# A change to a kernel

A Trainium2 kernel in raw Bass. Each change is traced through the code before it is run; then its result is given, and at the end why.

## The inputs

From the reference program:

~~~python
D_MODEL = 1024
BATCH = 1
SEQ = 512
DEPTH = 2
ATT_HEAD_DIM = 64
ATT_DIM = D_MODEL // 2
ATT_HEADS = ATT_DIM // ATT_HEAD_DIM
Q_BLOCK = 128
CONV_DIM = D_MODEL // 2
CONV_WIDTH = 3
POOL_WINDOWS = (2, 4, 8, 16)
N_POOL_GROUPS = len(POOL_WINDOWS)
POOL_DIM = D_MODEL // 2
POOL_GROUP_DIM = POOL_DIM // N_POOL_GROUPS
N_BRANCHES = 3
BRANCH_DIM = D_MODEL // 2
IN_COLS = 3 * ATT_DIM + 3 * CONV_DIM + POOL_DIM + N_BRANCHES * D_MODEL
PEER_HEADS = 8
N_KEYS = 128
N_EXPERTS = N_KEYS * N_KEYS
PEER_QUERY_DIM = 256
PEER_HALF_DIM = PEER_QUERY_DIM // 2
PEER_TOPK = 16
PEER_TOKEN_CHUNK = 128
PLE_DIM = 256
RMS_EPS = 1e-6
kernel_name = "hybrid_stickbreak_conv_pool_peer"
_drawn_inputs = setup_inputs
def setup_inputs(seed: int = 0) -> dict:
    key = jax.random.key(seed)
    ks = jax.random.split(key, 20)
    def nrm(k, shape, scale):
        return jax.random.normal(k, shape, jnp.float32) * scale
    return {
        "x": nrm(ks[0], (BATCH, SEQ, D_MODEL), 1.0),
        "p": nrm(ks[1], (DEPTH, BATCH, SEQ, PLE_DIM), 1.0),
        "norm_mix": 1.0 + nrm(ks[2], (DEPTH, D_MODEL), 0.02),
        "w_in": nrm(ks[3], (DEPTH, D_MODEL, IN_COLS), D_MODEL ** -0.5),
        "q_norm": 1.0 + nrm(ks[4], (DEPTH, ATT_HEAD_DIM), 0.02),
        "k_norm": 1.0 + nrm(ks[5], (DEPTH, ATT_HEAD_DIM), 0.02),
        "conv_w": nrm(ks[6], (DEPTH, CONV_WIDTH, CONV_DIM), CONV_WIDTH ** -0.5),
        "pool_w": nrm(ks[7], (DEPTH, N_POOL_GROUPS, POOL_GROUP_DIM, POOL_GROUP_DIM), POOL_GROUP_DIM ** -0.5),
        "pool_scale": 1.0 + nrm(ks[8], (DEPTH, POOL_DIM), 0.02),
        "w_branch": nrm(ks[9], (DEPTH, N_BRANCHES, BRANCH_DIM, D_MODEL), BRANCH_DIM ** -0.5),
        "w_out": nrm(ks[10], (DEPTH, D_MODEL, D_MODEL), D_MODEL ** -0.5),
        "norm_ffn": 1.0 + nrm(ks[11], (DEPTH, D_MODEL), 0.02),
        "w_query": nrm(ks[12], (DEPTH, D_MODEL, PEER_HEADS * PEER_QUERY_DIM), D_MODEL ** -0.5),
        "sub_keys": nrm(ks[13], (DEPTH, PEER_HEADS, 2, N_KEYS, PEER_HALF_DIM), PEER_HALF_DIM ** -0.5),
        "expert_u": nrm(ks[14], (DEPTH, N_EXPERTS, D_MODEL), D_MODEL ** -0.5),
        "expert_v": nrm(ks[15], (DEPTH, N_EXPERTS, D_MODEL), PEER_HEADS ** -0.5),
        "norm_ple": 1.0 + nrm(ks[16], (DEPTH, D_MODEL), 0.02),
        "w_ple_gate": nrm(ks[17], (DEPTH, D_MODEL, D_MODEL), D_MODEL ** -0.5),
        "w_ple_proj": nrm(ks[18], (DEPTH, PLE_DIM, D_MODEL), PLE_DIM ** -0.5),
    }
def setup_inputs(seed=0):
    import zlib
    import numpy as np
    out = dict(_drawn_inputs(seed))
    spreads = {}
    factors = {'q_norm': 4.365, 'k_norm': 4.07, 'pool_scale': 2.696, 'norm_ple': 32.829}
    for name, (base, spread) in spreads.items():
        noise = np.random.default_rng([zlib.crc32(name.encode()), seed]).standard_normal(out[name].shape)
        drawn = base * np.exp(spread * noise) if base else spread * noise
        out[name] = __import__('jax').numpy.asarray(drawn.astype(out[name].dtype))
    for name, factor in factors.items():
        out[name] = (out[name] * factor).astype(out[name].dtype)
    return out
~~~

## The kernel

This version passes the check below. Parts that the changes do not touch are left out, as marked.

~~~python
import concourse.bass as bass
from concourse import mybir
from contextlib import ExitStack, contextmanager
P = 128
D, SEQ, DEPTH = 1024, 512, 2
DC = D // P
DH, SCALE_ROOT = 64, 8.0
NBLK = SEQ // P
PAIRS = 4
GROUPS = 4
NB = 3
HP, NK, TOPK = 16, 128, 16
PH = HP // 2
SLOTS = PH * TOPK
EPS = 1e-6
RING, RAW, AHEAD = 8, 4, 4
EG = 4
NG = NK // EG
MT = 3
M = MT * P
N_MIX = 0
N_GATE = N_MIX + 8 * PAIRS
N_BR = N_GATE + NB * DC
N_OUT = N_BR + NB * DC // 2
N_QRY = N_OUT + DC
N_U = N_QRY + HP
N_V = N_U + NK
N_PT = N_V + NK
N_PLE = N_PT + 4
T = N_PLE + DC
assert T % RING == 0 and N_U % RING == 4 and N_V % RING == 4
EARLY = 15
LAST_E = 2 * (EARLY - 1)
X_ODD = N_U + EARLY * EG
X_END = X_ODD + 12 * (EARLY - 1)
assert X_END + 7 * EG == N_PT and NG == 2 * EARLY + 2
TURNS = ((12, 8), (12, 19), (9, 29))
HOT_E, POOL_E, LOOP_E, LAST_T = 36, 100, 100, 116
V_MIX = 0
V_BR = V_MIX + 8 * PAIRS
V_OUT = V_BR + NB * DC
V_QRY = V_OUT + DC
V_PA = V_QRY + HP
V_ADD = V_PA + DC // 2
V_PB = V_ADD + DC
V_ALL = V_PB + DC // 2
A_U = NB * DC
A_PLE = A_U + NK
A_ALL = A_PLE + DC
assert V_ALL % 4 == 0
C_GAIN = 0
C_QG = C_GAIN + DEPTH * 3 * DC
C_KG = C_QG + DEPTH
C_CW = C_KG + DEPTH
C_PS = C_CW + DEPTH * GROUPS * 3
C_WIN = C_PS + DEPTH * GROUPS
C_CNT = C_WIN + GROUPS
C_EPS = C_CNT + GROUPS * 16
C_QEPS = C_EPS + 1
NVEC = C_QEPS + 1
TB = 32
NTB = M // TB
QUADS = M // 4
HOT_END = HOT_E + 4 * NTB
HALF_Q = QUADS // 2
assert TB // 4 == DC and HOT_E + 2 * NTB == EARLY * EG and HOT_END < LOOP_E
DVE_LAYER, DVE_PAIR, DVE_TURN = 197, 11, 2
LOWEST = -3.0e38
class Steps:
    def __init__(self, eng, sem, passed):
        self.eng, self.sem, self.base, self.k, self.passed = eng, sem, 0, 0, passed
    def link(self, ins, apart=False):
        self.k += 1
        ins.then_inc(self.sem, 1)
        self.eng.wait_ge(self.sem, self.base + self.k)
        if apart:
            self.eng.sem_inc(self.passed, 1)
    @contextmanager
    def loop(self, trips, per):
        base, k = self.base, self.k
        with self.eng.Fori(0, trips) as i:
            self.base, self.k = i * per + (base + k), 0
            yield i
            assert self.k == per, f"steps in this loop: {self.k}"
        self.base, self.k = base, k + trips * per
def trunk_kernel(nc, xT, stream, keys, vec, out):
    f32, f32r, u32 = mybir.dt.float32, mybir.dt.float32r, mybir.dt.uint32
    ALU, ACT, AX = mybir.AluOpType, mybir.ActivationFunctionType, mybir.AxisListType
    gate_table = nc.dram_tensor("gate_table", (NTB, P, NK * TB), f32, kind="Internal").ap()
    early = nc.dram_tensor("early", (P, NK, SEQ), f32, kind="Internal").ap()
# ... lines 91 to 93 left out
    def area(size):
        top[0] += size
        return top[0] - size
    def sb(name, off, shape, dt=f32):
        return nc.alloc_sbuf_tensor_at(name, shape, dt, offset=off)
    KB = 1024
    o_h, o_c, o_raw, o_ring, o_x = area(16 * KB), area(4 * KB), area(16 * KB), area(64 * KB), area(32 * KB)
    o_r, o_t, o_b = area(32 * KB), area(19 * KB), area(24 * KB)
# ... lines 102 to 107 left out
    negones = sb("negones", o_c + 2048, [P, P])
    tri_r = sb("tri_r", o_c + 1536, [P, P], f32r)
    ones_r = sb("ones_r", o_c + 2048, [P, P], f32r)
    iota = sb("iota", o_c + 2560, [P, NK])
    vt = sb("vt", o_c + 3072, [P, NVEC])
    tailcol = sb("tailcol", o_c + 3712, [P, 1])
    tile0 = sb("tile0", o_c + 3744, [P, 1])
    raw = [sb(f"raw{i}", o_raw + 4 * KB * i, [P, 1024]) for i in range(RAW)]
    hi = [sb(f"hi{i}", o_ring + 8 * KB * i, [P, 1024], f32r) for i in range(RING)]
    lo = [sb(f"lo{i}", o_ring + 8 * KB * i + 4 * KB, [P, 1024], f32r) for i in range(RING)]
    xh = sb("xh", o_x, [P, DC, SEQ], f32r)
    xl = sb("xl", o_x + 16 * KB, [P, DC, SEQ], f32r)
    brh = sb("brh", o_x, [P, 2, GROUPS, SEQ], f32r)
    brl = sb("brl", o_x + 16 * KB, [P, 2, GROUPS, SEQ], f32r)
    sq = sb("sq", o_t + 39 * KB, [P, 2, SEQ])
    sqs = sb("sqs", o_t + 36 * KB, [P, SEQ])
    xt = sb("xt", o_t + 4 * KB, [P, 2, SEQ])
    rs = sb("rs", o_t + 8 * KB, [P, SEQ])
    attE = sb("attE", o_r, [P, NBLK, SEQ])
    attS = sb("attS", o_r + 8 * KB, [P, NBLK, SEQ])
    attW = sb("attW", o_r, [P, NBLK, SEQ])
    attSh = sb("attSh", o_r + 16 * KB, [P, NBLK, SEQ], f32r)
    attSl = sb("attSl", o_r + 8 * KB, [P, NBLK, SEQ], f32r)
    qb = sb("qb", o_r + 24 * KB, [P, SEQ])
    kb = sb("kb", o_r + 26 * KB, [P, SEQ])
    vb = sb("vb", o_r + 28 * KB, [P, NBLK, P])
    vT = sb("vT", o_r + 30 * KB, [P, SEQ])
    qrs = sb("qrs", o_t, [P, SEQ])
    ksq = sb("ksq", o_t + 2 * KB, [P, SEQ])
    ccb = sb("ccb", o_t + 4 * KB, [P, SEQ])
    uc = sb("uc", o_t + 6 * KB, [P, 2 + SEQ])
    pw = sb("pw", o_t + 8256, [P, 5, 16 + SEQ])
    pfirst = sb("pfirst", o_t + 8256 + 10560, [P, 16])
    pv = sb("pv", o_t, [P, SEQ])
    ph = sb("ph", o_r + 30 * KB, [P, SEQ], f32r)
    pl = sb("pl", o_t + 2 * KB, [P, SEQ], f32r)
    BR = sb("BR", o_b, [P, NB, GROUPS, SEQ])
    G3 = sb("G3", o_r, [P, NB, DC, SEQ])
    mh = sb("mh", o_r + 16 * KB, [P, DC, SEQ], f32r)
    ml = sb("ml", o_r + 32 * KB, [P, DC, SEQ], f32r)
    keyh = sb("keyh", o_r, [P, HP, NK], f32r)
    keyl = sb("keyl", o_r + 8 * KB, [P, HP, NK], f32r)
    qh = sb("qh", o_r + 16 * KB, [P, 2, SEQ], f32r)
    ql = sb("ql", o_r + 20 * KB, [P, 2, SEQ], f32r)
    keyraw = sb("keyraw", o_r + 24 * KB, [P, HP, NK])
    SC = sb("SC", o_t, [P, NBLK, HP, NK])
# ... lines 154 to 170 left out
    LB = sb("LB", o_r + 24 * KB, [P, 2, 4, NK])
    RB = sb("RB", o_r + 28 * KB, [P, 2, 4, NK])
# ... lines 173 to 192 left out
    with ctx:
        bank = [ctx.enter_context(nc.psum_tensor(f"bank{i}", [P, SEQ], f32)) for i in range(8)]
        def sem(name):
            return ctx.enter_context(nc.semaphore(name))
        x_in, vec_in, keys_in, out_done = [sem("x_in0"), sem("x_in1")], sem("vec_in"), sem("keys_in"), sem("out_done")
        raw_in = [sem(f"raw_in{i}") for i in range(RAW)]
        hi_split = sem("hi_split")
        lo_split = sem("lo_split")
        tile_done = sem("tile_done")
        half_out = sem("half_out")
        vout_ready, turned_back = sem("vout_ready"), sem("turned_back")
        tail_ready, axpy_done = sem("tail_ready"), sem("axpy_done")
        h_in, vrow_in = [sem("h_in0"), sem("h_in1")], [sem(f"vrow_in{i}") for i in range(4)]
        v_out = sem("v_out")
        dve_evac = sem("dve_evac")
        act_evac = sem("act_evac")
        const_ready = sem("const_ready")
        passed = sem("passed")
        sq_ready, sq_used, root_ready = sem("sq_ready"), sem("sq_used"), sem("root_ready")
        xt_ready, xh_ready, xl_ready = sem("xt_ready"), sem("xh_ready"), sem("xl_ready")
        ple_added = sem("ple_added")
        qk_sq, qk_ssq, qk_root = sem("qk_sq"), sem("qk_ssq"), sem("qk_root")
        v_turned, v_ready = sem("v_turned"), sem("v_ready")
        z_ready, abs_ready, ln_ready, sp_ready = sem("z_ready"), sem("abs_ready"), sem("ln_ready"), sem("sp_ready")
        sp_masked, arg_ready, w_ready, w_masked = sem("sp_masked"), sem("arg_ready"), sem("w_ready"), sem("w_masked")
        sp_hi, sp_lo, signs_ready = sem("sp_hi"), sem("sp_lo"), sem("signs_ready")
        pv_ready, pv_taken = sem("pv_ready"), sem("pv_taken")
        pooled, pooled_hi, pooled_lo = sem("pooled"), sem("pooled_hi"), sem("pooled_lo")
        br_hi, br_lo, mix_ready, mix_hi, mix_lo = sem("br_hi"), sem("br_lo"), sem("mix_ready"), sem("mix_hi"), sem("mix_lo")
        keys_hi, keys_lo, qh_ready, scores_out, sc_ready = sem("keys_hi"), sem("keys_lo"), sem("qh_ready"), sem("scores_out"), sem("sc_ready")
        top_ready, ex_ready, slots_ready, turned, tabs_ready = sem("top_ready"), sem("ex_ready"), sem("slots_ready"), sem("turned"), sem("tabs_ready")
        hot_ready = sem("hot_ready")
        hot_used = sem("hot_used")
        staged = sem("staged")
        table_out = [sem("table_out0"), sem("table_out1")]
        gate_in = [sem("gate_in0"), sem("gate_in1")]
        early_in, early_out = [sem("early_in0"), sem("early_in1")], [sem("early_out0"), sem("early_out1")]
        a_ready, ah_ready, al_ready = sem("a_ready"), sem("ah_ready"), sem("al_ready")
        exp_ready, dve_step, pool_step = sem("exp_ready"), sem("dve_step"), sem("pool_step")
        block = ctx.enter_context(nc.Block())
        def apart(eng):
            eng.sem_inc(passed, 1)
        def number(l, k, i=0):
            return l * T + i * 8 + k, l * (T // RAW) + i * 2 + k // RAW
        def width(k):
            k = k % T
            return P if k < N_GATE and k % 8 == 7 else SEQ if k in (N_PT, N_PT + 1) else 1024
        @block.sync
        def _(sp):
            def load(n, at):
                for r in range(RAW):
                    sp.wait_ge(lo_split, n + (r + 1))
                    sp.dma_start(raw[r][:, :], stream[bass.ds(at + r, 1), :, :].rearrange("a p n -> (a p) n"))\
                      .then_inc(raw_in[r], 16)
# ... lines 247 to 265 left out
        def _(pool):
# ... lines 267 to 270 left out
            steps.link(pool.iota(iota[:, :], [[1, NK]], base=0, channel_multiplier=0,
                                 allow_small_or_imprecise_dtypes=True))
            steps.link(pool.iota(tailcol[:, :], [[1, 1]], base=M, channel_multiplier=1,
                                 allow_small_or_imprecise_dtypes=True))
            for r in (0, DH):
                steps.link(pool.memset(headones[r:r + DH, r:r + DH], 1.0))
            steps.link(pool.affine_select(out=ident[:, :], in_=ones[:, :], compare_op=ALU.is_equal, fill=0.0,
                                          base=0, pattern=[[-1, P]], channel_multiplier=1))
            pool.affine_select(out=negtri[:, :], in_=negones[:, :], compare_op=ALU.is_ge, fill=0.0,
                               base=0, pattern=[[-1, P]], channel_multiplier=1).then_inc(const_ready, 1)
            def keep_later(buf, sb_, done):
                d = buf[:, sb_, sb_ * P:(sb_ + 1) * P]
                pool.affine_select(out=d, in_=d, compare_op=ALU.is_gt, fill=0.0,
                                   base=0, pattern=[[1, P]], channel_multiplier=-1).then_inc(done, 1)
            with pool.Fori(0, DEPTH) as l:
                with pool.Fori(0, 2 * PAIRS) as h:
                    a = l * (8 * PAIRS) + h * 4
                    for i, s in enumerate(reversed(range(NBLK))):
                        pool.wait_ge(sp_ready, a + i + 1)
                        apart(pool)
                        keep_later(attS, s, sp_masked)
                    for i, s in enumerate(reversed(range(NBLK))):
                        pool.wait_ge(w_ready, a + i + 1)
                        apart(pool)
                        keep_later(attW, s, w_masked)
                def gather_squares(o):
                    pool.wait_ge(sq_ready, o * DC + 2)
                    pool.tensor_tensor(sqs[:, :], sq[:, 0, :], sq[:, 1, :], ALU.add).then_inc(sq_used, 2)
                    for c in range(2, DC - 1):
                        pool.wait_ge(sq_ready, o * DC + c + 1)
                        pool.wait_ge(sq_used, 2 + o * DC + c)
                        pool.tensor_tensor(sqs[:, :], sqs[:, :], sq[:, c % 2, :], ALU.add).then_inc(sq_used, 1)
                gather_squares(l * 3 + 1)
                def split(k, i=0):
                    n = l * T + i * 8 + k
                    pool.wait_ge(hi_split, n + 1)
                    pool.tensor_tensor(lo[k % RING][:, :], raw[k % RAW][:, :], hi[k % RING][:, :].bitcast(f32),
                                       ALU.subtract).then_inc(lo_split, 1)
                pool.wait_ge(lo_split, RAW + l * T + N_U + AHEAD)
                apart(pool)
                with pool.Fori(0, (POOL_E - AHEAD) // 8) as c:
                    for k in range(8):
                        split(N_U + AHEAD + k, c)
                def cells(q):
                    apart(pool)
                    pool.indirect_dma_start(hval[:, q:q + 1], None, early_cells,
                                            bass.IndirectOffsetOnAxis(tail_h[:, q:q + 1], 0)).then_inc(h_in[q // 4 % 2], 16)
                def rows(j):
                    if j >= 4:
                        pool.wait_ge(axpy_done, l * SLOTS + (j - 2))
                    apart(pool)
                    pool.indirect_dma_start(vrow[j % 4][:, :], None, stream_rows,
                                            bass.IndirectOffsetOnAxis(tail_v[:, j:j + 1], 0)).then_inc(vrow_in[j % 4], 16)
# ... lines 324 to 335 left out
        def _(act):
# ... lines 337 to 344 left out
            def split(l, k, i=0):
                n, turn = number(l, k, i)
                w = width(k)
                act.wait_ge(raw_in[k % RAW], turn * 16 + 16)
                act.wait_ge(tile_done, n + 1)
                act.activation(hi[k % RING][:, 0:w], raw[k % RAW][:, 0:w], ACT.Copy).then_inc(hi_split, 1)
            def square(l, k, c):
                if k == 0:
                    act.wait_ge(ple_added, l * DC + c + 1)
                elif k == 1:
                    act.wait_ge(dve_evac, 4 + l * V_ALL + V_OUT + c + 1)
                else:
                    act.wait_ge(dve_evac, 4 + l * V_ALL + V_ADD + c + 1)
                act.wait_ge(sq_used, (l * 3 + k) * DC + c + 1)
                act.activation(sq[:, c % 2, :], hT[:, c, :], ACT.Square).then_inc(sq_ready, 1)
            def norm(l, k):
                o = l * 3 + k
                act.wait_ge(sq_used, 2 + o * DC + DC)
                act.activation(rs[:, :], bank[6][:, :], ACT.Sqrt, scale=1.0 / D, bias=vt[:, C_EPS:C_EPS + 1])\
                   .then_inc(root_ready, 1)
                for c in range(DC):
                    act.wait_ge(xt_ready, o * DC + c + 1)
                    act.activation(xh[:, c, :], xt[:, c % 2, :], ACT.Copy).then_inc(xh_ready, 1)
            for z in range(2):
                act.wait_ge(x_in[z], 16)
# ... lines 370 to 373 left out
            act.wait_ge(const_ready, 1)
            act.activation(tri_r[:, :], negtri[:, :], ACT.Copy).then_inc(signs_ready, 1)
            act.activation(ones_r[:, :], negones[:, :], ACT.Copy).then_inc(signs_ready, 1)
            act.wait_ge(vec_in, 16)
            with act.Fori(0, DEPTH) as l:
                norm(l, 0)
                with act.Fori(0, PAIRS) as b:
                    n0 = l * T + b * 8 + RING
                    s2 = l * (2 * PAIRS) + b * 2
                    act.wait_ge(tile_done, n0 + 1)
                    act.activation(ksq[:, :], bank[0][:, :], ACT.Square).then_inc(qk_sq, 1)
                    split(l, 4, b)
                    act.wait_ge(qk_ssq, s2 + 1)
                    act.activation(qrs[:, :], bank[2][:, :], ACT.Sqrt, bias=vt[:, C_QEPS:C_QEPS + 1])\
                       .then_inc(qk_root, 1)
                    act.wait_ge(tile_done, n0 + 2)
                    act.activation(ksq[:, :], bank[1][:, :], ACT.Square).then_inc(qk_sq, 1)
                    split(l, 5, b)
                    act.wait_ge(qk_ssq, s2 + 2)
                    act.activation(ksq[:, :], bank[3][:, :], ACT.Sqrt, scale=1.0 / DH, bias=vt[:, C_EPS:C_EPS + 1])\
                       .then_inc(qk_root, 1)
                    act.preload_act_table_set("natural_log_exp_and_others")
                    split(l, 6, b)
                    for h in range(2):
                        a = (s2 + h) * 4
                        for i, s in enumerate(reversed(range(NBLK))):
                            act.wait_ge(abs_ready, a + i + 1)
                            act.activation(attE[:, s, s * P:SEQ], attE[:, s, s * P:SEQ], ACT.Exp, scale=-1.0)\
                               .then_inc(exp_ready, 1)
                        for i, s in enumerate(reversed(range(NBLK))):
                            act.wait_ge(exp_ready, a + i + 1)
                            act.activation(attE[:, s, s * P:SEQ], attE[:, s, s * P:SEQ], ACT.Ln, bias=1.0)\
                               .then_inc(ln_ready, 1)
                        for i, s in enumerate(reversed(range(NBLK))):
                            act.wait_ge(sp_masked, a + i + 1)
                            act.activation(attSh[:, s, s * P:SEQ], attS[:, s, s * P:SEQ], ACT.Copy).then_inc(sp_hi, 1)
                        split(l, 7 if h == 0 else 9, b)
                        if h:
                            act.wait_ge(pooled, l * PAIRS + b + 1)
                            act.activation(ph[:, :], pv[:, :], ACT.Copy).then_inc(pooled_hi, 1)
                        for i, s in enumerate(reversed(range(NBLK))):
                            act.wait_ge(arg_ready, a + i + 1)
                            act.activation(attW[:, s, s * P:SEQ], bank[4 + s][:, s * P:SEQ], ACT.Exp)\
                               .then_inc(w_ready, 1)
                        split(l, 8 if h == 0 else 10, b)
                    split(l, 11, b)
                act.wait_ge(dve_evac, 4 + l * V_ALL + V_BR)
                apart(act)
                with act.Fori(0, NB) as j:
                    for m in range(DC):
                        act.wait_ge(tile_done, RING + l * T + N_GATE + j * 8 + m + 1)
                        act.activation(G3[:, bass.ds(j, 1), m, :].rearrange("p a t -> p (a t)"), bank[4 + m % 2][:, :],
                                       ACT.Sigmoid).then_inc(act_evac, 1)
                        split(l, N_GATE + m + AHEAD, j)
                for j in range(NB):
                    if j < 2:
                        act.wait_ge(tile_done, RING + l * T + N_BR)
                    else:
                        act.wait_ge(tile_done, RING + l * T + N_BR + DC // 2)
                    for c in range(GROUPS):
                        act.activation(brh[:, j % 2, c, :], BR[:, j, c, :], ACT.Copy).then_inc(br_hi, 1)
                    if j > 0:
                        for k in range(DC // 2):
                            split(l, N_BR + (j - 1) * (DC // 2) + k + AHEAD)
                for m in range(DC):
                    if m % 2 == 0:
                        split(l, N_BR + DC + m // 2 + AHEAD)
                    act.wait_ge(mix_ready, l * DC + m + 1)
                    act.activation(mh[:, m, :], G3[:, 0, m, :], ACT.Copy).then_inc(mix_hi, 1)
                for m in range(DC):
                    split(l, N_OUT + m + AHEAD)
# ... lines 445 to 449 left out
                act.wait_ge(keys_in, l * 16 + 16)
                act.activation(keyh[:, :, :], keyraw[:, :, :], ACT.Copy).then_inc(keys_hi, 1)
                def take_scores(l, i, k):
                    act.wait_ge(scores_out, l * HP + i * 8 + k + 1)
                    act.activation(SC[:, :, bass.ds(i * 8 + k, 1), :].rearrange("p c a k -> p c (a k)"),
                                   bank[2 + k % 2][:, :].rearrange("p (c k) -> p c k", k=NK), ACT.Copy)\
                       .then_inc(sc_ready, 1)
                with act.Fori(0, HP // 8) as i:
                    for k in range(8):
                        act.wait_ge(tile_done, RING + l * T + N_QRY + i * 8 + k + 1)
                        act.activation(qh[:, k % 2, :], bank[k % 2][:, :], ACT.Copy).then_inc(qh_ready, 1)
                        split(l, N_QRY + k + AHEAD, i)
                        if k:
# ... lines 463 to 466 left out
                def dense_gelu(k, row, i=0):
                    e = k - N_U
                    act.wait_ge(tile_done, RING + l * T + i * 8 + k + 1)
                    act.wait_ge(early_out[k % 2], l * (NK * 8) + i * 64 + (16 + e // 2 * 16))
                    act.activation(eo[:, k % 2, :], bank[4 + k % 2][:, :], ACT.Gelu_apprx_tanh).then_inc(act_evac, 1)
                    split(l, k + AHEAD, i)
                    act.wait_ge(act_evac, 2 + l * A_ALL + A_U + i * 8 + e + 1)
                    act.dma_start(early[:, bass.ds(row, 1), :].rearrange("p a t -> p (a t)"), eo[:, k % 2, :])\
                       .then_inc(early_out[k % 2], 16)
                def even(e):
                    return e // EG * 2 * EG + e % EG
                def odd(e):
                    return even(e - EARLY * EG) + EG
                def exponents(c):
                    act.wait_ge(top_ready, l * NBLK + c + 1)
                    act.activation(ex[:, :, :], ex[:, :, :], ACT.Exp).then_inc(ex_ready, 1)
                for e in range(HOT_E):
# ... lines 484 to 489 left out
                for part, row in enumerate((even(HOT_E), odd(EARLY * EG))):
                    with act.Fori(0, NTB // 4) as i:
                        for b in range(2):
                            act.wait_ge(table_out[b], l * (NTB * 8) + i * 16 + (part * NTB * 4 + 16))
                            for z in range(4):
                                for q in range(2):
# ... lines 496 to 501 left out
                                dense_gelu(N_U + HOT_E + part * 2 * NTB + e, i * 16 + (row + even(e)), i)
                            act.wait_ge(staged, 2 + l * QUADS + i * 16 + (part * HALF_Q + b * 8 + 8))
                            act.dma_start(gate_table[bass.ds(i * 2 + (part * NTB // 2 + b), 1), :, :]
                                          .rearrange("a p n -> (a p) n"),
# ... lines 506 to 513 left out
                def fetch(g, r, u):
                    act.dma_start(gb[:, u, :, :],
                                  gate_table[:, :, bass.ds(g * (EG * TB), EG * TB)].rearrange("b p n -> p b n"))\
                       .then_inc(gate_in[u], 16)
                    act.dma_start(eb[:, u, :, :], early[:, bass.ds(g * EG, EG), 0:M]).then_inc(early_in[u], 16)
                def high(g, u):
                    act.wait_ge(a_ready, l * NG + g + 1)
                    act.activation(ah[:, u, :, :], af[:, :, :], ACT.Copy).then_inc(ah_ready, 1)
                for e in range(LAST_T, NK):
                    dense_gelu(N_U + e, e)
# ... lines 524 to 533 left out
                apart(act)
                def period(i, z, prep=True, ahead=True):
                    k0 = N_V + z * EG + AHEAD
                    split(l, k0, i)
                    if prep:
                        act.wait_ge(tile_done, RING + l * T + i * 8 + N_V + z * EG)
                        high(i * 2 + z + 1, 1 - z)
                        if ahead:
                            fetch(i * 2 + z + 3, 0, 1 - z)
                    for k in range(1, EG):
                        split(l, k0 + k, i)
# ... lines 545 to 569 left out
        def _(dve):
# ... lines 571 to 577 left out
            def split(l, k, i=0):
                n, _ = number(l, k, i)
                w = width(k)
                dve.wait_ge(hi_split, n + 1)
                dve.tensor_tensor(lo[k % RING][:, 0:w], raw[k % RAW][:, 0:w],
                                  hi[k % RING][:, 0:w].bitcast(f32), ALU.subtract).then_inc(lo_split, 1)
            def inverse(l, k):
                dve.wait_ge(root_ready, l * 3 + k + 1)
                link(dve.reciprocal(rs[:, :], rs[:, :]))
            def norm(l, k):
                o = l * 3 + k
                def low(c):
                    dve.wait_ge(xh_ready, o * DC + c + 1)
                    dve.tensor_tensor(xl[:, c, :], xt[:, c % 2, :], xh[:, c, :].bitcast(f32), ALU.subtract)\
                       .then_inc(xl_ready, 1)
# ... lines 593 to 601 left out
                dve.wait_ge(xl_ready, o * DC + DC)
                apart(dve)
            dve.wait_ge(vec_in, 16)
            for z in range(2):
# ... lines 606 to 610 left out
            with steps.loop(DEPTH, DVE_LAYER) as l:
                inverse(l, 0)
                norm(l, 0)
                dve.memset(uc[:, 0:2], 0.0)
                link(dve.memset(pw[:, :, 0:16], 0.0), True)
                with steps.loop(PAIRS, DVE_PAIR) as b:
                    n0 = l * T + b * 8 + RING
                    s1 = l * PAIRS + b
                    split(l, 4, b)
                    def taken(n):
                        dve.wait_ge(dve_evac, 4 + l * V_ALL + b * 8 + n)
                    dve.wait_ge(qk_root, s1 * 2 + 1)
                    link(dve.reciprocal(qrs[:, :], qrs[:, :]))
                    dve.scalar_tensor_tensor(qb[:, :], bank[0][:, :], vt[:, bass.ds(l + C_QG, 1)], qrs[:, :],
                                             ALU.mult, ALU.mult).then_inc(dve_evac, 1)
                    split(l, 5, b)
                    dve.wait_ge(tile_done, n0 + 3)
                    dve.tensor_copy(vT[:, :], bank[4][:, :]).then_inc(dve_evac, 1)
                    dve.wait_ge(qk_root, s1 * 2 + 2)
                    link(dve.reciprocal(ksq[:, :], ksq[:, :]))
                    dve.scalar_tensor_tensor(kb[:, :], bank[1][:, :], vt[:, bass.ds(l + C_KG, 1)], ksq[:, :],
                                             ALU.mult, ALU.mult).then_inc(dve_evac, 1)
                    def softplus(h, meanwhile):
                        a = s1 * 8 + h * 4
                        for i, s in enumerate(reversed(range(NBLK))):
                            dve.wait_ge(z_ready, a + i + 1)
                            dve.tensor_scalar(attE[:, s, s * P:SEQ].bitcast(u32), bank[4 + s][:, s * P:SEQ].bitcast(u32),
                                              0x7FFFFFFF, None, ALU.bitwise_and).then_inc(abs_ready, 1)
                        if meanwhile is not None:
                            meanwhile()
                        for i, s in enumerate(reversed(range(NBLK))):
                            dve.wait_ge(ln_ready, a + i + 1)
                            dve.scalar_tensor_tensor(attS[:, s, s * P:SEQ], bank[4 + s][:, s * P:SEQ], 0.0,
                                                     attE[:, s, s * P:SEQ], ALU.max, ALU.add).then_inc(sp_ready, 1)
                        for i, s in enumerate(reversed(range(NBLK))):
                            dve.wait_ge(sp_hi, a + i + 1)
                            dve.tensor_tensor(attSl[:, s, s * P:SEQ], attS[:, s, s * P:SEQ],
                                              attSh[:, s, s * P:SEQ].bitcast(f32), ALU.subtract).then_inc(sp_lo, 1)
                    def turn_v():
                        dve.wait_ge(v_turned, s1 + 1)
                        dve.tensor_copy(vb[:, :, :].rearrange("p s c -> p (s c)"), bank[2][:, :]).then_inc(v_ready, 1)
                        split(l, 6, b)
                    def pool_tokens():
                        taken(4)
                        for w in range(GROUPS):
                            link(dve.tensor_tensor(pw[:, w + 1, 16:], pw[:, w, 16:], pw[:, w, 16 - (1 << w):16 + SEQ - (1 << w)],
                                                   ALU.add))
                        total = pw[:, bass.ds(b + 1, 1), :].rearrange("p a t -> p (a t)")
                        link(dve.scalar_tensor_tensor(pv[:, :], total[:, 16:], vt[:, bass.ds(b + C_WIN, 1)], pw[:, 0, 16:],
                                                      ALU.mult, ALU.subtract))
                        link(dve.tensor_tensor(pfirst[:, :], total[:, 16:32], vt[:, bass.ds(b * 16 + C_CNT, 16)], ALU.mult))
                        dve.tensor_tensor(pv[:, 0:16], pfirst[:, :], pw[:, 0, 16:32], ALU.subtract).then_inc(pooled, 1)
                    softplus(0, turn_v)
                    dve.wait_ge(tile_done, n0 + 4)
                    dve.tensor_copy(pw[:, 0, 16:], bank[0][:, :]).then_inc(dve_evac, 1)
                    split(l, 7, b)
                    dve.wait_ge(tile_done, n0 + 5)
                    dve.tensor_copy(ccb[:, :], bank[1][:, :]).then_inc(dve_evac, 1)
                    pool_tokens()
                    split(l, 8, b)
                    softplus(1, None)
                    split(l, 9, b)
                    dve.wait_ge(pooled_hi, s1 + 1)
                    dve.tensor_tensor(pl[:, :], pv[:, :], ph[:, :].bitcast(f32), ALU.subtract).then_inc(pooled_lo, 1)
                    taken(5)
                    dve.wait_ge(tile_done, n0 + 6)
# ... lines 677 to 679 left out
                    def tap(j):
                        return vt[:, bass.ds(l * (GROUPS * 3) + b * 3 + (C_CW + j), 1)]
                    link(dve.tensor_scalar(y, uc[:, 0:SEQ], tap(0), None, ALU.mult))
                    for j in (1, 2):
                        link(dve.scalar_tensor_tensor(y, uc[:, j:j + SEQ], tap(j), y, ALU.mult, ALU.add))
                    split(l, 10, b)
                    dve.wait_ge(tile_done, n0 + 7)
                    dve.tensor_tensor(y, bank[1][:, :], y, ALU.mult).then_inc(dve_evac, 1)
                    dve.wait_ge(pv_ready, s1 + 1)
                    dve.tensor_copy(BR[:, 0, bass.ds(b, 1), :].rearrange("p a t -> p (a t)"), bank[3][:, :])\
                       .then_inc(pv_taken, 1)
# ... lines 691 to 698 left out
                def branch_low(j):
                    for c in range(GROUPS):
                        dve.wait_ge(br_hi, (l * NB + j) * GROUPS + c + 1)
                        dve.tensor_tensor(brl[:, j % 2, c, :], BR[:, j, c, :], brh[:, j % 2, c, :].bitcast(f32), ALU.subtract)\
                           .then_inc(br_lo, 1)
                def mixed_low(m):
                    dve.wait_ge(mix_hi, l * DC + m + 1)
                    dve.tensor_tensor(ml[:, m, :], G3[:, 0, m, :], mh[:, m, :].bitcast(f32), ALU.subtract).then_inc(mix_lo, 1)
                branch_low(0)
                for j in range(NB):
                    for m in range(DC):
# ... lines 710 to 721 left out
                        if j:
# ... lines 723 to 726 left out
                            else:
                                add.then_inc(mix_ready, 1)
                                if m:
                                    mixed_low(m - 1)
                mixed_low(DC - 1)
                for m in range(DC):
                    dve.wait_ge(tile_done, RING + l * T + N_OUT + m + 1)
                    dve.tensor_tensor(hT[:, m, :], hT[:, m, :], bank[m % 2][:, :], ALU.add).then_inc(dve_evac, 1)
                    split(l, N_OUT + m + AHEAD)
                inverse(l, 1)
                norm(l, 1)
                dve.wait_ge(keys_hi, l + 1)
                dve.tensor_tensor(keyl[:, :, :], keyraw[:, :, :], keyh[:, :, :].bitcast(f32), ALU.subtract).then_inc(keys_lo, 1)
                with dve.Fori(0, HP // 8) as i:
                    for k in range(8):
# ... lines 742 to 745 left out
                def take_tabs(c):
                    dve.wait_ge(turned, l * MT + c + 1)
                    dve.tensor_copy(tabs[:, :, c * P:(c + 1) * P],
                                    bank[6][:, 0:3 * P].rearrange("p (z t) -> p z t", z=3)).then_inc(tabs_ready, 1)
                def select(c):
                    def batch(n, op):
                        for j in range(n):
                            last = op(j)
                        link(last, True)
                    def sc(j):
                        return SC[:, c, j, :]
# ... lines 757 to 766 left out
                    def cd(j):
                        return cand[:, j, :, :].rearrange("p a b -> p (a b)")
# ... lines 769 to 780 left out
                    for z, eq in ((0, eqi), (1, eqj)):
# ... lines 782 to 785 left out
                        link(dve.tensor_reduce(slot3[:, z, :, :], eq[:, :, :, :], AX.X, ALU.add))
                    dve.wait_ge(ex_ready, l * NBLK + c + 1)
                    link(dve.tensor_reduce(ssum[:, 0, :], ex[:, :, :], AX.X, ALU.add))
                    link(dve.reciprocal(ssum[:, 1, :], ssum[:, 0, :]))
# ... lines 790 to 817 left out
                def flat(t):
                    return t.rearrange("p (h k) -> p h k", k=TOPK)
# ... lines 820 to 832 left out
                def gated(g, u, turn):
                    dve.wait_ge(gate_in[u], l * (NG * 8) + turn * 16)
                    dve.wait_ge(early_in[u], l * (NG * 8) + turn * 16)
                    dve.tensor_tensor(af[:, :, :].rearrange("p k (b t) -> p k b t", t=TB),
                                      eb[:, u, :, :].rearrange("p k (b t) -> p k b t", t=TB),
                                      gb[:, u, :, :].rearrange("p b (k t) -> p k b t", t=TB), ALU.mult).then_inc(a_ready, 1)
                def low(g, u):
                    dve.wait_ge(ah_ready, l * NG + g + 1)
                    dve.tensor_tensor(al[:, u, :, :], af[:, :, :], ah[:, u, :, :].bitcast(f32), ALU.subtract)\
                       .then_inc(al_ready, 1)
                def period(i, z, prep=True):
                    k0 = N_V + z * EG + AHEAD
                    if prep:
# ... lines 846 to 850 left out
                    for r in range(4):
                        dve.wait_ge(vrow_in[r], l * (SLOTS * 4) + i * 32 + (z * 16 + 16))
                        dve.wait_ge(axpy_done, l * SLOTS + i * 8 + (z * 4 + r + 1))
                        dve.scalar_tensor_tensor(acc[:, :], vrow[r][:, :], aval[:, z, r:r + 1], acc[:, :],
                                                 ALU.mult, ALU.add).then_inc(axpy_done, 1)
                        split(l, k0 + r, i)
                        if prep and r == 1:
# ... lines 858 to 877 left out
                def project(m):
                    if m < DC - 1:
                        dve.wait_ge(v_out, l * (DC - 1) + m + 1)
                    else:
                        dve.wait_ge(tile_done, RING + l * T + N_PLE)
                    dve.tensor_copy(pj[:, m, :], bank[(6 if m < DC // 2 else 4) + m % 2][:, :]).then_inc(dve_evac, 1)
                for m in range(DC // 2):
                    project(m)
                    split(l, N_PT + m + AHEAD)
                for c in range(DC):
                    dve.wait_ge(turned_back, l * DC + c + 1)
                    dve.tensor_tensor(hT[:, c, :], hT[:, c, :], bank[c % 4][:, :], ALU.add).then_inc(dve_evac, 1)
                project(DC // 2)
                inverse(l, 2)
# ... lines 892 to 894 left out
                for m in range(DC):
                    dve.wait_ge(act_evac, 2 + l * A_ALL + A_PLE + m + 1)
                    link(dve.tensor_tensor(pj[:, m, :], pj[:, m, :], ge[:, m % 2, :], ALU.mult))
                    dve.tensor_tensor(hT[:, m, :], hT[:, m, :], pj[:, m, :], ALU.add).then_inc(ple_added, 1)
                    split(l, N_PLE + m + AHEAD)
        @block.tensor
        def _(pe):
# ... lines 902 to 905 left out
            def three(out_ap, w, mov_h, mov_l, first, last):
                slot, a = w
                for i, (st, mv) in enumerate(((hi, mov_h), (hi, mov_l), (lo, mov_h))):
                    ins = pe.matmul(out_ap, st[slot][:, a:a + P], mv, start=first and i == 0, stop=last and i == 2)
                return ins
            def dense(l, k, out_ap, mov, i=0, after=None, half=None):
                if half != 1:
                    pe.wait_ge(lo_split, RAW + l * T + i * 8 + k + 1)
                for c in range(DC) if half is None else range(half * DC // 2, (half + 1) * DC // 2):
                    if after is not None:
                        pe.wait_ge(after[0], after[1] + c + 1)
                    ins = three(out_ap, (k % RING, c * P), mov[0][:, c, :], mov[1][:, c, :], c == 0, c == DC - 1)
                if half != 0:
                    ins.then_inc(tile_done, 1)
            def norm_sum(l, k, c):
                pe.wait_ge(sq_ready, (l * 3 + k) * DC + c + 1)
                pe.matmul(bank[6][:, :], ones[:, :], sq[:, c % 2, :], start=c == 0, stop=c == DC - 1,
                          skip_group_check=True).then_inc(sq_used, 1)
            def last_sums(o):
                pe.wait_ge(sq_used, 2 + o * DC + DC - 1)
                pe.matmul(bank[6][:, :], ones[:, :], sqs[:, :], start=True, stop=False, skip_group_check=True)
                pe.wait_ge(sq_ready, o * DC + DC)
                pe.matmul(bank[6][:, :], ones[:, :], sq[:, 1, :], start=False, stop=True,
                          skip_group_check=True).then_inc(sq_used, 1)
            for c in range(DC):
                norm_sum(0, 0, c)
            pe.wait_ge(signs_ready, 2)
            with pe.Fori(0, DEPTH) as l:
                with pe.Fori(0, PAIRS) as b:
                    s1 = l * PAIRS + b
                    v0 = l * V_ALL + b * 8
                    def taken(n):
                        pe.wait_ge(dve_evac, v0 + 4 + n)
                    def mix(k, to, half=None):
                        dense(l, k, bank[to][:, :], (xh, xl), b, (xl_ready, l * 3 * DC) if k == 0 else None, half)
                    def ssq(z):
                        pe.wait_ge(qk_sq, s1 * 2 + z + 1)
                        pe.matmul(bank[2 + z][:, :], headones[:, :], ksq[:, :], start=True, stop=True).then_inc(qk_ssq, 1)
                    def scores(h):
                        r = h * DH
                        for s in reversed(range(NBLK)):
                            pe.matmul(bank[4 + s][:, s * P:SEQ], kb[r:r + DH, s * P:(s + 1) * P], qb[r:r + DH, s * P:SEQ],
                                      start=True, stop=True, skip_group_check=True).then_inc(z_ready, 1)
                    def remain(h):
                        a = s1 * 8 + h * 4
                        for i, s in enumerate(reversed(range(NBLK))):
                            pe.wait_ge(sp_lo, a + i + 1)
                            for j in range(s, NBLK):
                                for part in (attSh, attSl):
                                    ins = pe.matmul(bank[4 + s][:, j * P:SEQ], (tri_r if j == s else ones_r)[:, :],
                                                    part[:, j, j * P:SEQ], start=False, stop=True, skip_group_check=True)
                            ins.then_inc(arg_ready, 1)
                    def weigh(h):
                        r = h * DH
                        pe.wait_ge(w_masked, s1 * 8 + h * 4 + 4)
                        for s in range(NBLK):
                            ins = pe.matmul(bank[3][r:r + DH, s * P:SEQ], vb[:, s, r:r + DH], attW[:, s, s * P:SEQ],
                                            start=s == 0, stop=s == NBLK - 1, skip_group_check=True)
                        return ins
                    taken(-1)
                    mix(0, 0)
                    taken(0)
                    mix(1, 1)
                    ssq(0)
                    mix(2, 4, 0)
                    pe.wait_ge(pv_taken, s1 + 1)
                    ssq(1)
                    mix(2, 4, 1)
                    taken(1)
                    mix(3, 0)
                    taken(3)
                    scores(0)
                    for s in range(NBLK):
                        ins = pe.transpose(bank[2][:, s * P:(s + 1) * P], vT[:, s * P:(s + 1) * P], ident[:, :])
                    ins.then_inc(v_turned, 1)
# ... lines 981 to 983 left out
                    mix(5, 0, 0)
                    pe.wait_ge(v_ready, s1 + 1)
                    weigh(0)
                    scores(1)
# ... lines 988 to 991 left out
                    mix(6, 1, 1)
                    pe.wait_ge(pooled_lo, s1 + 1)
                    pe.wait_ge(lo_split, RAW + l * T + b * 8 + 8)
                    three(bank[2][:, :], (7, 0), ph[:, :], pl[:, :], True, True).then_inc(tile_done, 1)
                    weigh(1).then_inc(pv_ready, 1)
                with pe.Fori(0, NB) as j:
# ... lines 998 to 1000 left out
                for j in range(NB):
                    for m in range(DC):
# ... lines 1003 to 1006 left out
                        for c in range(GROUPS):
                            if m == 0:
                                pe.wait_ge(br_lo, (l * NB + j) * GROUPS + c + 1)
                            ins = three(bank[m % 2][:, :], (k % RING, (m % 2 * GROUPS + c) * P), brh[:, j % 2, c, :],
                                        brl[:, j % 2, c, :], c == 0, c == GROUPS - 1)
                        ins.then_inc(tile_done if m % 2 else half_out, 1)
                for m in range(DC):
                    pe.wait_ge(dve_evac, 4 + l * V_ALL + V_OUT + m - 1)
# ... lines 1015 to 1037 left out
                def experts(e, n, i=0):
                    for k in range(e, e + n):
                        pe.wait_ge(act_evac, l * A_ALL + A_U + i * 8 + k + 1)
                        dense(l, N_U + k, bank[4 + k % 2][:, :], (xh, xl), i)
                def turn_slots(c):
                    pe.wait_ge(slots_ready, l * MT + c + 1)
                    for z in range(3):
                        ins = pe.transpose(bank[6][:, z * P:(z + 1) * P], slot3[:, z, :, :].rearrange("p h k -> p (h k)"),
                                           ident[:, :])
                    ins.then_inc(turned, 1)
# ... lines 1048 to 1074 left out
                experts(LAST_T, NK - LAST_T)
                def values(i, z, first=False, last=False):
                    pe.wait_ge(al_ready, l * NG + i * 2 + z + 1)
                    for k in range(EG):
# ... lines 1079 to 1132 left out
def _tiles(w):
    k, n = w.shape
    return w.reshape(k // P, P, n // P, P).transpose(2, 1, 0, 3).reshape(n // P, P, -1)
# ... lines 1136 to 1155 left out
def kernel(**inputs):
# ... lines 1157 to 1176 left out
    ins = {"xT": xT, "stream": stream, "keys": keys, "vec": vec}
    nc = bacc.Bacc("TRN2", target_bir_lowering=False, num_devices=1)
    aps = [nc.dram_tensor(f"in_{k}", v.shape, mybir.dt.from_np(v.dtype), kind="ExternalInput").ap() for k, v in ins.items()]
    out = nc.dram_tensor("out_0", (P, DC, SEQ), mybir.dt.float32, kind="ExternalOutput").ap()
# ... lines 1181 to 1185 left out
~~~

## The check

Each version is built for the chip and then run in the instruction-level simulator with its race detector on. The run must end, and the outputs must be finite and agree with the reference within bounds. A version can fail by a data race, a semaphore race, a deadlock, NaN or inf, wrong values, a read of memory that it has not written, or a refusal by the build. The simulator fills memory that was never written with NaN and refuses most reads of bytes that still belong to an earlier tile. The race detector takes semaphore waits and drains, with what follows from them, as order. Queue order serves between TensorE's matmuls and transposes, except in the row-tile case below; on another engine it does not order a compute instruction's write after an earlier compute instruction's read, whatever the distance. It also counts as data races, when nothing orders them, two engines on one PSUM bank and 32-partition quadrant, reads included; two matmuls from different row tiles of one tiling mode into one bank and quadrant; and two Pool instructions in which different Q7 cores both read or both write the same 16 partitions, the cores being counted from each operand's start partition. A wait on an engine's compute instruction covers its earlier compute instructions. Most reads of SBUF or PSUM bytes last written under another tensor's name are refused, padding included.

## Change 1, to the kernel above

~~~diff
--- before.py
+++ after.py
@@ -127,6 +127,9 @@
     attS = sb("attS", o_r + 8 * KB, [P, NBLK, SEQ])
     attW = sb("attW", o_r, [P, NBLK, SEQ])
     attSh = sb("attSh", o_r + 16 * KB, [P, NBLK, SEQ], f32r)
+    laterS = [sb("laterS0", o_r + 6 * KB, [P, 384]), sb("laterS1", o_r + 4 * KB, [P, 256])]
+    laterH = [sb("laterH0", o_r + 22 * KB, [P, 384], f32r), sb("laterH1", o_r + 20 * KB, [P, 256], f32r)]
+    laterL = [sb("laterL0", o_r + 6 * KB, [P, 384], f32r), sb("laterL1", o_r + 4 * KB, [P, 256], f32r)]
     attSl = sb("attSl", o_r + 8 * KB, [P, NBLK, SEQ], f32r)
     qb = sb("qb", o_r + 24 * KB, [P, SEQ])
     kb = sb("kb", o_r + 26 * KB, [P, SEQ])
@@ -216,6 +219,7 @@
         z_ready, abs_ready, ln_ready, sp_ready = sem("z_ready"), sem("abs_ready"), sem("ln_ready"), sem("sp_ready")
         sp_masked, arg_ready, w_ready, w_masked = sem("sp_masked"), sem("arg_ready"), sem("w_ready"), sem("w_masked")
         sp_hi, sp_lo, signs_ready = sem("sp_hi"), sem("sp_lo"), sem("signs_ready")
+        later_ready, later_hi, later_lo = sem("later_ready"), sem("later_hi"), sem("later_lo")
         pv_ready, pv_taken = sem("pv_ready"), sem("pv_taken")
         pooled, pooled_hi, pooled_lo = sem("pooled"), sem("pooled_hi"), sem("pooled_lo")
         br_hi, br_lo, mix_ready, mix_hi, mix_lo = sem("br_hi"), sem("br_lo"), sem("mix_ready"), sem("mix_hi"), sem("mix_lo")
@@ -289,6 +293,16 @@
                         pool.wait_ge(sp_ready, a + i + 1)
                         apart(pool)
                         keep_later(attS, s, sp_masked)
+                    r = l * (4 * PAIRS) + h * 2
+                    pool.wait_ge(sp_masked, a + 3)
+                    apart(pool)
+                    pool.tensor_copy(laterS[1][:, 0:P], attS[:, 2, 2 * P:3 * P])
+                    pool.tensor_tensor(laterS[1][:, P:2 * P], attS[:, 2, 3 * P:SEQ], attS[:, 3, 3 * P:SEQ], ALU.add)\
+                        .then_inc(later_ready, 1)
+                    pool.tensor_copy(laterS[0][:, 0:P], attS[:, 1, P:2 * P])
+                    pool.wait_ge(later_ready, r + 1)
+                    pool.tensor_tensor(laterS[0][:, P:3 * P], attS[:, 1, 2 * P:SEQ], laterS[1][:, :], ALU.add)\
+                        .then_inc(later_ready, 1)
                     for i, s in enumerate(reversed(range(NBLK))):
                         pool.wait_ge(w_ready, a + i + 1)
                         apart(pool)
@@ -407,6 +421,9 @@
                         for i, s in enumerate(reversed(range(NBLK))):
                             act.wait_ge(sp_masked, a + i + 1)
                             act.activation(attSh[:, s, s * P:SEQ], attS[:, s, s * P:SEQ], ACT.Copy).then_inc(sp_hi, 1)
+                        for i in range(2):
+                            act.wait_ge(later_ready, (s2 + h) * 2 + i + 1)
+                            act.activation(laterH[1 - i][:, :], laterS[1 - i][:, :], ACT.Copy).then_inc(later_hi, 1)
                         split(l, 7 if h == 0 else 9, b)
                         if h:
                             act.wait_ge(pooled, l * PAIRS + b + 1)
@@ -646,6 +663,10 @@
                             dve.wait_ge(sp_hi, a + i + 1)
                             dve.tensor_tensor(attSl[:, s, s * P:SEQ], attS[:, s, s * P:SEQ],
                                               attSh[:, s, s * P:SEQ].bitcast(f32), ALU.subtract).then_inc(sp_lo, 1)
+                        for i in range(2):
+                            dve.wait_ge(later_hi, s1 * 4 + h * 2 + i + 1)
+                            dve.tensor_tensor(laterL[1 - i][:, :], laterS[1 - i][:, :], laterH[1 - i][:, :].bitcast(f32),
+                                              ALU.subtract).then_inc(later_lo, 1)
                     def turn_v():
                         dve.wait_ge(v_turned, s1 + 1)
                         dve.tensor_copy(vb[:, :, :].rearrange("p s c -> p (s c)"), bank[2][:, :]).then_inc(v_ready, 1)
@@ -950,10 +971,18 @@
                         a = s1 * 8 + h * 4
                         for i, s in enumerate(reversed(range(NBLK))):
                             pe.wait_ge(sp_lo, a + i + 1)
-                            for j in range(s, NBLK):
+                            for part in (attSh, attSl):
+                                ins = pe.matmul(bank[4 + s][:, s * P:SEQ], tri_r[:, :], part[:, s, s * P:SEQ],
+                                                start=False, stop=True, skip_group_check=True)
+                            if s == 2:
                                 for part in (attSh, attSl):
-                                    ins = pe.matmul(bank[4 + s][:, j * P:SEQ], (tri_r if j == s else ones_r)[:, :],
-                                                    part[:, j, j * P:SEQ], start=False, stop=True, skip_group_check=True)
+                                    ins = pe.matmul(bank[4 + s][:, 3 * P:SEQ], ones_r[:, :], part[:, 3, 3 * P:SEQ],
+                                                    start=False, stop=True, skip_group_check=True)
+                            if s < 2:
+                                pe.wait_ge(later_lo, s1 * 4 + h * 2 + 2 - s)
+                                for part in (laterH, laterL):
+                                    ins = pe.matmul(bank[4 + s][:, (s + 1) * P:SEQ], ones_r[:, :], part[s][:, :],
+                                                    start=False, stop=True, skip_group_check=True)
                             ins.then_inc(arg_ready, 1)
                     def weigh(h):
                         r = h * DH
~~~

### Trace

1. The hunks in order.
 - Buffers: `laterS`/`laterL` 0 at o_r+6 KB (1536 B) and 1 at o_r+4 KB (1024 B); `laterH` 0 at o_r+22 KB and 1 at o_r+20 KB.
 - Semaphores `later_ready`, `later_hi`, `later_lo`.
 - Pool: after the four `keep_later(attS, ...)` calls, two copies and two adds read `attS` and write `laterS`, with two increments of `later_ready`.
 - ACT: two Copies `laterS` to `laterH`, incrementing `later_hi`.
 - DVE: two subtracts into `laterL`, incrementing `later_lo`.
 - PE: `remain` keeps the triangle matmuls, keeps ones matmuls of block 3 for s=2, and for s<2 uses one ones pair over `laterH[s]`, `laterL[s]`.

2. Do the new buffers overlap live columns? `attE`/`attW` row s begins at o_r + 2 KB*s and is used only from column s*P. Row 3 spans 6 to 8 KB with live columns 384 to 511, at 7.5 KB and above; `laterS0` ends at 6 KB + 1536 B = 7.5 KB. Row 2 spans 4 to 6 KB with live columns from 5 KB; `laterS1` ends at 5 KB. In `attSh` (o_r+16 KB) rows 3 and 2 start at 22 KB and 20 KB, and `laterH` takes the same unused heads. The address ranges are disjoint from the live slices.

3. Are the sums the right ones? The old code added, for s=1, ones·S2 into columns 256.. and ones·S3 into columns 384... `laterS[1]` holds S2 at 0:128 and S2+S3 at 128:256, and is added to `bank[5][:, 256:512]`. For s=0, `laterS[0]` holds S1 at 0:128, then S1 plus `laterS[1]` over 256 columns, added to `bank[4][:, 128:512]`, 384 wide. The s=2 case keeps block 3 with `attSh`, `attSl`. The algebra holds and the shapes match.

4. Do the counts agree? Per head there are 2 increments of each new semaphore. Pool: r = l*16 + h*2 with 8 heads per layer. First head waits 1; the last head of layer 0 (h=7) waits 15; layer 1's first waits 17. ACT uses (s2+h)*2+i+1 with s2 = l*8+b*2, giving 1, 2 at first, 15, 16 for b=3, h=1. DVE uses s1*4+h*2+i+1, the same values. PE waits +1 for s=1 and +2 for s=0, matching DVE's order, i=0 being index 1. These counts are consistent and each semaphore has one incrementing engine.

5. Is the Pool chain itself ordered? `pool.wait_ge(sp_masked, a + 3)` covers the masks of s=3, 2 and 1, which are the rows read. The last add reads `laterS[1]` after `later_ready >= r + 1`, and that wait covers the earlier copy into columns 0:128. The later `.then_inc` covers the copy into `laterS[0]`. Operands are SBUF only, as the Trainium skill requires of GpSimd on its PSUM page.

6. Who else writes the bytes the Pool reads? `attSl = sb("attSl", o_r + 8 * KB, ...)` has the same address as `attS = sb("attS", o_r + 8 * KB, ...)`. DVE's subtract therefore overwrites `attS` in place: `dve.tensor_tensor(attSl[:, s, s * P:SEQ], attS[:, s, s * P:SEQ], ...)`. In the version before, the only other reader of `attS` after masking was ACT's Copy into `attSh`, and `dve.wait_ge(sp_hi, a + i + 1)` ordered that read before the overwrite. The new Pool reads of rows 1, 2 and 3 are additional readers.

7. Does any wait put those Pool reads before the overwrite? First head, a=0, s=3. Pool masks row 3, `sp_masked` becomes 1. ACT waits `sp_masked >= 1`, copies, `sp_hi` becomes 1. DVE waits `sp_hi >= 1` and writes `attSl[:, 3, 384:512]`. All this depends only on the first mask. Pool's read of `attS[:, 3, 3 * P:SEQ]` comes in the first add, after masks of rows 2, 1 and 0 are issued and after a wait on `sp_masked >= 3`. DVE waits on `later_hi`, which follows `later_ready`, only in the new loop after all four `attSl` subtracts. So no wait orders DVE's write after the Pool read.

8. Could the opposite order be guaranteed instead? Pool's waits before the read are `sp_ready` and its own `sp_masked`; `sp_ready` comes from DVE's earlier write of `attS`, ahead of the `attSl` subtracts. Nothing from `sp_lo` reaches Pool. The pair is unordered in both directions. Row 2 has the same shape: DVE needs `sp_hi >= 2`, while Pool reads row 2 after `sp_masked >= 3`. Row 1 needs `sp_hi >= 3`, which needs `sp_masked >= 3`, the same event that releases Pool: unordered as well.

9. What happens in each timing? If Pool reads first, DVE's write is an unordered write after read. If DVE writes first, Pool reads the low residual in place of S, under the name `attS` over bytes last written as `attSl`. That second timing would also meet the name rule and would ruin the sums, but the unordered pair is there on every schedule, in the first pair's first head.

10. Remaining places. Reuse by the next head: Pool writes `laterS` again only after `sp_ready`, which needs `z_ready` from `scores(1)`, issued by PE after `remain(0)`'s `arg_ready` uses via `weigh(0)`; PE work completes in program order, so `laterL` reads precede it. `laterL` over `laterS` is written by DVE after `later_hi`, so ACT's read is ordered; for `laterS[1]`, Pool's read in the last add is ordered against DVE's `laterL[1]` write only from `later_ready >= 2`, yet DVE's i=0 subtract waits only for `later_hi` +1, which needs `later_ready` +1. Pool's read of `laterS[1]` is thus a second unordered pair of the same kind.

11. Could there be a cycle of waits? Pool needs only its own masks, ACT needs Pool, DVE needs ACT, PE needs DVE; none waits back within the head. No hang is visible.

12. Forecast: the most certain fault is the unordered pair of Pool's reads of `attS` rows 3, 2, 1 against DVE's in-place `attSl` writes, joined by `laterS[1]` against `laterL[1]`. A name refusal or wrong sums depends on timing and comes from the same pair; a data race is the expected first failure.

Verdict before the run: it fails with a data race (chance of passing: 3 in 100).

### Result

The version read memory that it had not written, or went out of bounds.

~~~text
RuntimeError: Attempt to read data for sbuf tensor attS_90 (id: 47) accessed memory that's potentially conflicting with
  - attSl_99 (line 98, 
~~~

## Trying a fix

Steps 6 to 9 found this fault. The refused read names `attS_90`, and the conflicting writer is `attSl_99`: the timing in which DVE's subtract lands before the Pool reads. The message is cut after "line 98". Step 10's pair, `laterS[1]` against `laterL[1]`, needs the same order.

~~~diff
--- before.py
+++ after.py
@@ -660,4 +660,5 @@
                             dve.scalar_tensor_tensor(attS[:, s, s * P:SEQ], bank[4 + s][:, s * P:SEQ], 0.0,
                                                      attE[:, s, s * P:SEQ], ALU.max, ALU.add).then_inc(sp_ready, 1)
+                        dve.wait_ge(later_ready, s1 * 4 + h * 2 + 2)
                         for i, s in enumerate(reversed(range(NBLK))):
                             dve.wait_ge(sp_hi, a + i + 1)
~~~

The second increment of `later_ready` comes from Pool's last add, so the wait covers every Pool read of `attS` and of `laterS[1]` before `attSl` or `laterL` is written. The count is 2 for the first head and 18 for layer 1's first, as on Pool. Pool needs only `sp_ready`, which DVE has already issued, so no cycle arises. The remaining risk is a hidden overlap or order fault in left-out lines. Chance of passing: 88 in 100.

The patched version passed the check.

The run confirms that one wait on `later_ready` removes the refused read and brings no deadlock; it was not on a chip, and no run tests the `laterS[1]` pair alone. The patch cures the fault with more order than needed: rows 3 and 2 need only the first increment, yet their subtracts now wait for Pool's last add too. The forecast's "Pool needs only `sp_ready`" is false: Pool also waits on its own `sp_masked` and `later_ready`.

## Why change 1 failed

The rule comes from the check's terms: most reads of bytes last written under another tensor's name are refused. Before the change, `sp_hi` was enough to protect these rows, because ACT's Copy was the only other reader after masking.

A chip could be harmed too: the Trainium skill's architecture overview calls unsynchronised access to one memory a real hazard, and Pool could sum the low residual instead of S.

The trace in hindsight. Steps 6 to 8 found the cause; the error is in the ranking. Step 9 passed over "If DVE writes first, Pool reads the low residual in place of S" because "the unordered pair is there on every schedule", and step 12 put the race first, calling a name refusal dependent on timing. Which of the two timings the code favours was never traced.

The printed code points to it. DVE's row 3 write needs one mask and one ACT Copy of 128 columns, and it stands behind DVE's own four `attS` writes, which step 7's "All this depends only on the first mask" leaves out. Pool's row 3 read stands behind three more masks, the last of which waits for the fourth of those writes, then the wait for three masks and a `tensor_copy`. With DVE first, the refused read stops the run. No durations are printed, so the code makes this likely rather than certain.

Step 10's second pair is real by the code: Pool's last add reads `laterS[1]`, while DVE's `laterL[1]` write needs only the first `later_ready`. No run shows it failing. The patched version lacks it, because DVE has already waited for the second increment before its first `attSl` subtract.

Step 11's "Pool needs only its own masks" and "none waits back within the head" are false: the masks wait for DVE's `sp_ready`, and later in the head Pool waits for ACT's `w_ready`, which needs PE's `arg_ready`. Its conclusion stands, because DVE issues the `sp_ready` writes before it waits on any of the new semaphores, and Pool makes both increments of `later_ready` before it waits for `w_ready`.

To carry over. When a change adds a reader of a buffer that another engine overwrites in place under a second name, check that the overwrite waits for the new reader. If it does not, count what each side must finish first, since an overwrite that comes early can be met as a refused read rather than a race report.
